# A change to a kernel

A Trainium2 kernel in raw Bass. Each change is traced through the code before it is run; then its result is given, and at the end why.

## The inputs

From the reference program:

~~~python
D_MODEL = 2048
BATCH = 1
SEQ = 512
DEPTH = 2
DEC_BATCH = 8
DEC_SEQ = 1
PAST_LEN = 2048
PAGE_SIZE = 128
HEAD_DIM = 128
H_A = D_MODEL // (2 * HEAD_DIM)
G_A = 2
R_A = H_A // G_A
CMP_BLOCK = 32
CMP_HID = 256
SEL_BLOCK = 64
N_SEL = 16
WINDOW = 512
H_B = D_MODEL // (2 * HEAD_DIM)
G_B = 2
R_B = H_B // G_B
H_IDX = 16
D_IDX = 128
TOPK_MAX = 256
D_CONV = D_MODEL
CONV_W = 3
N_BUCKETS = 32
REL_MAX_DIST = 1024
Q_BLOCK = 128
RMS_EPS = 1e-6
NEG = -1e30
SEL_FORCE = 1e4
N_ATT = (DEPTH + 1) // 2
N_CONV = DEPTH // 2
ATT_SPLIT = (H_A * HEAD_DIM,) + (G_A * HEAD_DIM,) * 6 + (3 * H_A, H_A * HEAD_DIM, H_B * HEAD_DIM, G_B * HEAD_DIM, G_B * HEAD_DIM, H_IDX * D_IDX, H_IDX, D_IDX, H_B * HEAD_DIM)
P_ATT = sum(ATT_SPLIT)
D_ATT_OUT = (H_A + H_B) * HEAD_DIM
kernel_name = 'hybrid_nsa_dsa_shortconv_decoder_step'
~~~

The reference program's inputs, by name, type and shape:

~~~text
x_prompt: float32 [1, 512, 2048]
x_sample: float32 [8, 1, 2048]
cache_nsa_cmp_k: float32 [1, 160, 128, 2, 128]
cache_nsa_cmp_v: float32 [1, 160, 128, 2, 128]
cache_nsa_slc_k: float32 [1, 160, 128, 2, 128]
cache_nsa_slc_v: float32 [1, 160, 128, 2, 128]
state_nsa_win_k: float32 [1, 8, 512, 2, 128]
state_nsa_win_v: float32 [1, 8, 512, 2, 128]
cache_dsa_k: float32 [1, 160, 128, 2, 128]
cache_dsa_v: float32 [1, 160, 128, 2, 128]
cache_dsa_idx_k: float32 [1, 160, 128, 128]
state_conv: float32 [1, 8, 2, 2048]
page_table: int32 [8, 16]
c_prompt: float32 [1, 2048]
c_sample: float32 [8, 2048]
w_ada: float32 [2, 2048, 6144]
b_ada: float32 [2, 6144]
norm_g: float32 [2, 2048]
rel_bias: float32 [32, 16]
w_in_att: float32 [1, 2048, 8360]
w_out_att: float32 [1, 2048, 2048]
cmp_pe_k: float32 [1, 32, 128]
cmp_w1_k: float32 [1, 4096, 256]
cmp_w2_k: float32 [1, 256, 128]
cmp_pe_v: float32 [1, 32, 128]
cmp_w1_v: float32 [1, 4096, 256]
cmp_w2_v: float32 [1, 256, 128]
w_in_conv: float32 [1, 2048, 8192]
conv_w: float32 [1, 3, 2048]
conv_b: float32 [1, 2048]
w_out_conv: float32 [1, 2048, 2048]
final_norm_g: float32 [2048]
~~~

## The kernel

This version passes the check below. Parts that the changes do not touch are left out, as marked.

~~~python
from contextlib import ExitStack, contextmanager
import concourse.bass as bass
from concourse import mybir
F32 = mybir.dt.float32
F32R = mybir.dt.float32r
I32 = mybir.dt.int32
ALU = mybir.AluOpType
ACT = mybir.ActivationFunctionType
AX = mybir.AxisListType.X
P = 128
D = 2048
KT = D // P
T = 512
TT = T // P
NS = 8
TC = T + NS
HC = TC // 2
C9 = 1 + NS
G = 2
NH = 8
NI = 16
PAST = 2048
PG = 16
NPOOL = 160
WIN = 512
CB = 32
NCB = PAST // CB
CH = 256
TOPK_P = 128
TOPK_S = 256
NEG = -1e30
TAKEN = -3e38
# ... lines 33 to 35 left out
QA, KC, VC, KS, VS, KW, VW, ZA, QB, KB, VB, QI, KI, ZB, GW = 0, 8, 10, 12, 14, 16, 18, 20, 28, 36, 38, 40, 56, 57, 65
# ... lines 37 to 44 left out
C_FIRST = C_S4 + C9
C_BLK = C_FIRST + 1
# ... lines 47 to 50 left out
BREV = 640
class Kernel:
    def __init__(self, nc, ctx, ins, outs):
        self.nc, self.ctx, self.i, self.o = nc, ctx, ins, outs
        self.stages, self.stage_sems = 0, []
        self.psum = ctx.enter_context(nc.psum_tensor("psum", [P, 8, 512], F32))
    def sb(self, name, shape, dt=F32, ctx=None):
        return (ctx or self.ctx).enter_context(self.nc.sbuf_tensor(name, shape, dt))
    def sem(self, name):
        handle = self.nc.alloc_semaphore(name=f"{name}_{self.stages}")
        if self.stages:
            self.stage_sems.append(handle)
        return handle
    @contextmanager
    def stage(self):
        self.stages += 1
        self.stage_sems = []
        yield
        numbers = sorted(s.num for s in self.stage_sems)
        while numbers:
            n = next((i for i in range(1, len(numbers)) if numbers[i] != numbers[0] + i), len(numbers))
            self.nc.gpsimd.sem_clear(range(numbers[0], numbers[0] + n))
            numbers = numbers[n:]
        for s in self.stage_sems:
            self.nc.release_semaphore(s)
        self.nc.all_engine_barrier()
# ... lines 77 to 82 left out
class Split:
# ... lines 84 to 97 left out
    def matmuls(self, pe, s, j, banks, ready=None):
# ... lines 99 to 108 left out
    def pair(self, pe, s, banks, ready):
        k = self.k
        for step in range(KT + 4):
            for i, kt in ((0, step), (1, step - 4)):
# ... lines 113 to 117 left out
                if i == 0:
                    sem, count = ready(kt)
# ... lines 120 to 131 left out
class Ada:
    def __init__(self, k, ctx, bank, tag):
        self.k, self.bank = k, bank
        self.rows_kept, self.turned, self.kept = (k.sem(f"ada_{n}") for n in ("rows_kept", "turned", "kept"))
        self.rows = k.sb(f"ada_rows{tag}", [P, 512], ctx=ctx)
# ... lines 137 to 147 left out
    def keep_rows(self, act, n, c, j=0, turns=0):
        act.wait_ge(self.k.w_free[n % 4], j * turns + (n // 4 + 1))
        act.wait_ge(self.turned, j + (c + 1))
        act.activation(self.rows[:, :], self.k.psum[:, self.bank, :], ACT.Copy).then_inc(self.rows_kept, 1)
# ... lines 152 to 158 left out
    def add_bias(self, dve, at, c, j=0):
# ... lines 160 to 163 left out
    def __init__(self, k, layer, ctx, hp=None, buffers=None):
        self.k, self.layer, self.hp = k, layer, hp
        self.at, self.steps = 48 * layer, 0
        self.sq_done, self.sum_mm, self.step, self.root, self.scaled, self.high, self.fin = (k.sem(f"nm{layer}_{n}") for n in ("square", "sum", "step", "root", "scaled", "high", "fin"))
# ... lines 168 to 188 left out
        for hf in range(2):
# ... lines 190 to 196 left out
        k, step, then = self.k, self.step, self.then
        v, t, rs = self.v, self.t, self.rs
        dve.wait_ge(self.sum_mm, count)
        for hf in range(2):
# ... lines 201 to 214 left out
        k, step, then, n = self.k, self.step, self.then, kts.stop - kts.start
# ... lines 216 to 240 left out
    nc, ps = k.nc, k.psum
# ... lines 242 to 371 left out
def stage_project(k):
    nc, ps = k.nc, k.psum
# ... lines 374 to 383 left out
    def rounds(eng, body, *more):
# ... lines 385 to 393 left out
    with ExitStack() as ctx:
# ... lines 395 to 400 left out
        with nc.Block() as block:
# ... lines 402 to 421 left out
            def _(pe):
# ... lines 423 to 440 left out
                def bias():
# ... lines 442 to 448 left out
            def _(act):
# ... lines 450 to 473 left out
                def copies(j):
# ... lines 475 to 478 left out
                    rows = k.bias_heads.rearrange("(h c) -> h c", c=BREV).unsqueeze(1)
# ... lines 480 to 491 left out
            def _(dve):
# ... lines 493 to 509 left out
                def bias():
# ... lines 511 to 519 left out
            def _(pool):
                def store(t, j):
# ... lines 522 to 533 left out
                    to = k.proj[t] if t >= 64 else k.proj[bass.ds(j * 4 + t, 1)].rearrange("o p c -> (o p) c")
# ... lines 535 to 547 left out
def off(i):
    return P * (i * (i + 1) // 2)
def stage_rows_and_index(k):
    nc, ps = k.nc, k.psum
    pairs = [(KC, "cmp_k"), (VC, "cmp_v"), (KS, "slc_k"), (VS, "slc_v"), (KW, "win_k"), (VW, "win_v"), (KB, "dsa_k"), (VB, "dsa_v"), (KI, "idx_k")]
    tiles = [(GW, None)] + pairs
    table_in, turned, kept = (k.sem(f"rw_{n}") for n in ("table_in", "turned", "kept"))
    tile_in, rows_out = ([k.sem(f"rw_{n}{b}") for b in range(2)] for n in ("tile_in", "out"))
    got, zero, gated, step, out, back = (k.sem(f"sq_{n}") for n in ("got", "zero", "gated", "step", "out", "back"))
    q_in, mm_done, relu_done, added, cut = [k.sem("ip_q_in0"), k.sem("ip_q_in1")], *(k.sem(f"ip_{n}") for n in ("mm", "relu", "added", "cut"))
    k_in = k.sem("ip_k_in")
    with ExitStack() as ctx:
        src = k.sb("rw_src", [P, 2, 2, TC], ctx=ctx)
        rows = k.sb("rw_rows", [P, 2, TT, 256], ctx=ctx)
# ... lines 562 to 566 left out
        def parts(name):
            return 2 if name and name != "idx_k" else 1
        with nc.Block() as block:
# ... lines 570 to 615 left out
            def _(act):
# ... lines 617 to 619 left out
                for n, (tile, name) in enumerate(tiles):
# ... lines 621 to 623 left out
                    act.wait_ge(kept, 2 * (n + 1))
                    flat = "a b (i p) g d -> p (a b i) (g d)" if width == 256 else "a b (i p) d -> p (a b i) d"
                    flat_s = "a b t g d -> (a b t) (g d)" if width == 256 else "a b t d -> (a b t) d"
                    act.dma_start(k.o[name + "_p"].rearrange(flat, p=P), rows[:, n % 2, :, 0:width]).then_inc(rows_out[n % 2], 16)
# ... lines 628 to 647 left out
            def _(dve):
                dve.memset(sc[:, :], 0.0).then_inc(added, 2)
                for n, (tile, name) in enumerate(tiles):
                    width, b = P * parts(name), 3 * (n % 2)
                    dve.wait_ge(turned, n + 1)
                    whole = ps[:, b:b + 2, :].rearrange("p b (i c) -> p (b i) c", c=256)
                    if not name:
                        dve.tensor_copy(k.gw[:, :, 0:NGA], whole[:, :, 0:NGA])
                        dve.tensor_copy(k.gw[:, :, NGA:NGW], whole[:, :, WI_ROW:WI_ROW + NI]).then_inc(kept, 1)
                        dve.tensor_copy(k.gws[:, 0:NGA], ps[0:NS, b + 2, 0:NGA])
                        dve.tensor_copy(k.gws[:, NGA:NGW], ps[0:NS, b + 2, WI_ROW:WI_ROW + NI]).then_inc(kept, 1)
# ... lines 659 to 661 left out
                    dve.tensor_copy(rows[:, n % 2, :, 0:width], whole[:, :, 0:width]).then_inc(kept, 1)
                    dve.tensor_copy(rows_s[:, n % 2, 0:width], ps[0:NS, b + 2, 0:width]).then_inc(kept, 1)
                    if n == 2:
# ... lines 665 to 669 left out
                        dve.reciprocal(k.gws[:, 0:NGA], k.gws[:, 0:NGA]).then_inc(gated, 1)
# ... lines 671 to 683 left out
                for pad, tile in ((k.qpa, QA), (k.qpb, QB)):
                    for s in range(NS):
                        at = s * 64 + s % 4 * NH
                        own = pad[:, at:at + 72].rearrange("p (g h) -> p g h", g=G)[:, :, 0:4]
                        dve.tensor_scalar(own, k.sT[:, tile:tile + NH, s].rearrange("p (g h) -> p g h", g=G), SCALE, None, ALU.mult).then_inc(step, 1)
# ... lines 689 to 691 left out
                dve.tensor_scalar(k.wsel[:, :], k.const[:, C_BD16:C_BD16 + NS], k.wi_s[:, 0:1], None, ALU.mult).then_inc(step, 1)
                dve.wait_ge(step, 1 + 2 * NH + NI)
            @block.gpsimd
            def _(pool):
# ... lines 696 to 700 left out
                for i in range(TT):
                    d = sc[:, off(i + 1) - P:off(i + 1)]
                    pool.affine_select(out=d, in_=d, compare_op=ALU.is_ge, fill=NEG, base=0, pattern=[[-1, P]], channel_multiplier=1).then_inc(cut, 1)
                pool.wait_ge(cut, TT)
                pool.wait_ge(zero, 2)
def load_pages(k, sp, cache, dst, arrived, s, first, count):
    _, pages = k.nc.values_load_multi_w_load_instructions(k.pages[0:1, bass.ds(s * PG + first, count)], engines=[sp.engine], min_val=0, max_val=NPOOL - 1,
                                                          skip_runtime_bounds_check_because="a page table holds numbers of pages of the pool only")
    for g, page in enumerate(pages):
        src = cache[0, bass.ds(page, 1)]
        src = src.rearrange("o p g d -> (o p) (g d)") if len(src.shape) == 4 else src.rearrange("o p d -> (o p) d")
        sp.dma_start(dst[:, g, :], src).then_inc(arrived, 16)
def load_w1(k, eng, which):
    eng.dma_start(k.w1[which], k.i["cmp_w1_" + which][0].rearrange("(l d) n -> d l n", d=P)).then_inc(k.w1_in[which], 16)
def stage_index_sample(k):
    nc, ps = k.nc, k.psum
    arrived = [k.sem("is_arrived0"), k.sem("is_arrived1")]
    turned, kept, used, qcopy, relu_done, summed, scored, step = (k.sem(f"is_{n}") for n in
        ("turned", "kept", "used", "qcopy", "relu", "summed", "scored", "step"))
    with ExitStack() as ctx:
        pg = k.sb("is_pages", [P, 2, PG, P], ctx=ctx)
# ... lines 722 to 725 left out
        with nc.Block() as block:
            @block.sync
            def _(sp):
                with sp.Fori(0, NS // 2) as j:
                    for b in range(2):
                        sp.wait_ge(turned, j * 8 + (4 * b + 4))
# ... lines 732 to 734 left out
            def _(pe):
                pe.sem_inc(turned, 8)
                pe.sem_inc(used, 2)
                pe.sem_inc(kept, 2)
# ... lines 739 to 743 left out
                def turn_keys(j2, s):
                    pe.wait_ge(arrived[s % 2], (j2 + s - s % 2) * (8 * PG) + 16 * PG)
                    for c in range(4):
                        pe.wait_ge(kept, j2 * 4 + (4 * s + c + 1))
                        for g in range(4):
                            mm = pe.transpose(ps[:, 5 + c % 2, g * P:(g + 1) * P], pg[:, s % 2, c * 4 + g, :], k.ident)
                        mm.then_inc(turned, 1)
                def add_logits(j2, s):
                    pe.wait_ge(qcopy, j2 + (s + 1))
                    pe.wait_ge(kept, j2 * 4 + (4 * s + 6))
# ... lines 754 to 757 left out
                with pe.Fori(0, NS // 2 - 1) as j:
# ... lines 759 to 767 left out
                pe.matmul(ps[0:NS, 4, 0:1], k.wsel[:, :], rl[:, PAST:PAST + 1], start=True, stop=True).then_inc(scored, 1)
            @block.scalar
            def _(act):
                with act.Fori(0, NS // 2) as j:
                    for b in range(2):
                        act.wait_ge(turned, j * 8 + (4 * b + 4))
                        load_pages(k, act, k.i["cache_dsa_idx_k"], pg[:, b, 8:16], arrived[b], j * 2 + b, 8, 8)
                act.wait_ge(used, NS + 2)
                act.wait_ge(summed, 1)
                for c in range(4):
                    nc.scalar.activation(rl[:, c * 512:(c + 1) * 512], ps[:, c, :], ACT.Relu).then_inc(relu_done, 1)
                nc.scalar.activation(rl[:, PAST:PAST + 1], ps[:, 4, 0:1], ACT.Relu).then_inc(relu_done, 1)
            @block.vector
            def _(dve):
                with dve.Fori(0, NS // 2) as j:
                    for b in range(2):
                        dve.wait_ge(used, j * 2 + (b + 1))
                        dve.tensor_copy(qs[:, b, :], k.qpi[:, bass.ds(j * 256 + b * P, P)]).then_inc(qcopy, 1)
                        for c in range(4):
                            dve.wait_ge(turned, j * 8 + (8 + 4 * b + c + 1))
                            dve.tensor_copy(kt[:, b, c * 512:(c + 1) * 512], ps[:, 5 + c % 2, :]).then_inc(kept, 1)
                dve.wait_ge(scored, 1)
# ... lines 790 to 936 stand in the diff
                        at = j2 * (2 * W * rounds) + 2 * W * (rounds * n + q)
                        for i, (sc, b) in enumerate(scores):
                            dve.wait_ge(picked, at + (i + 1))
                            settle(k, dve)
                            dve.max(b, sc).then_inc(picked, 1)
                        for i, (sc, b) in enumerate(scores):
# ... lines 943 to 975 stand in the diff
    PHASES = [(kind, 0) for kind in KINDS] + [(kind, 1) for kind in VALUES]
    INFO = {"slc": (0, PG, "cache_nsa_slc_k", "cache_nsa_slc_v", KS, "slc_v_s", 1),
            "win": (0, WIN // P, "state_nsa_win_k", "state_nsa_win_v", KW, "win_v_s", 2),
            "dsa": (1, PG, "cache_dsa_k", "cache_dsa_v", KB, "dsa_v_s", None)}
    vnew_in, turned, kept, used, padded, vused, o_kept, o_turned, added = (
        k.sem("at_" + n) for n in ("vnew", "turned", "kept", "used", "padded", "vused", "o_kept", "o_turned", "added"))
    top, maxed, top_all, shifted, topped, exped, summed, sum_all, rated, prob, diag, pt_mm, placed = (
        {kind: k.sem(f"at_{n}_{kind}") for kind in KINDS}
        for n in ("top", "maxed", "top_all", "shifted", "topped", "exp", "summed", "sum_all", "rated", "prob", "diag", "pt", "placed"))
    cs_mm, cs_step, cs_exp, cs_grouped, cs_out, cs_kept = (k.sem(f"cs_{n}") for n in ("mm", "step", "exp", "grouped", "out", "ct_kept"))
    SLOTS = 8
    arrived = [k.sem(f"at_arrived{b}") for b in range(SLOTS)]
    fills = [(kind, kv, f) for kind, kv in PHASES for f in range(NS * INFO[kind][1] // 8)]
    fill_of = {what: n for n, what in enumerate(fills)}
    shows, seen = [], [0] * SLOTS
    for n, (kind, _, _) in enumerate(fills):
        seen[n % SLOTS] += 16 * (2 if kind == "win" else 8)
        shows.append(seen[n % SLOTS])
    chunk0, run0, total, runs_all = {}, {}, 0, 0
    for kind in KINDS:
        chunk0[kind] = total
# ... lines 997 to 1000 left out
    MISC, OUT = {"slc": 2, "dsa": 7, "win": 7}, {"slc": 0, "dsa": 5, "win": 1}
    CS_STEPS = 14
    with ExitStack() as ctx:
        more = k.sb("at_slots", [P, SLOTS - 4, 2048], ctx=ctx)
        kt = k.sb("at_kt", [P, 2, G, PAST], ctx=ctx)
        p = k.sb("at_p", [P, 2, 512], ctx=ctx)
        pts_all = k.sb("at_pts", [P, NS, PG, 32], ctx=ctx)
        pts_win = k.sb("at_ptw", [P, NS, WIN // P, 32], ctx=ctx)
        pns = k.sb("at_pns", [NS, 2, NS, 32], ctx=ctx)
        vnew = k.sb("at_vn", [NS, len(KINDS), 256], ctx=ctx)
        o = k.sb("at_o", [P, 2, 256], ctx=ctx)
        st = k.sb("at_st", [P, len(KINDS), 4, 2], ctx=ctx)
        tops = k.sb("at_tops", [2, 4, 32], ctx=ctx)
        pn = k.sb("at_pn", [32, len(KINDS), 2], ctx=ctx)
        pd = k.sb("at_pd", [32, len(KINDS), 2, NS], ctx=ctx)
        cs_p, cs_pt = p[0:NS * NH, 0, 0:2 * NCB].rearrange("r (a n) -> r a n", a=2), p[:, 1, 0:NS * NH]
        cs_st = k.sb("cs_stat", [NS * NH, 4], ctx=ctx)
        best = k.sb("cs_best", [NS * G, 8], ctx=ctx)
# ... lines 1019 to 1029 left out
        def fill(eng, n):
            if n >= SLOTS:
                kind, kv, f = fills[n - SLOTS]
                if kv == 0:
                    eng.wait_ge(turned, chunk0[kind] + 4 * f + 4)
                else:
                    eng.wait_ge(vused, run0[kind] + (2 * f + 2 if kind == "win" else f + 1))
            kind, kv, f = fills[n]
            name = INFO[kind][2 + kv]
            if kind == "win":
                for i in range(2):
                    eng.dma_start(slot(n)[:, 4 * i:4 * i + 4, :], k.i[name][0, 2 * f + i].rearrange("(n p) g d -> p n (g d)", p=P)).then_inc(arrived[n % SLOTS], 16)
            else:
                load_pages(k, eng, k.i[name], slot(n), arrived[n % SLOTS], f // 2, f % 2 * 8, 8)
        with nc.Block() as block:
# ... lines 1045 to 1060 left out
            def _(pe):
                def start_new(kind):
                    mixer, ktile = INFO[kind][0], INFO[kind][4]
                    qp, to = (k.qpa, k.qpb)[mixer], ps[0:32, MISC[kind], :]
# ... lines 1065 to 1071 left out
                def start_logits(kind):
# ... lines 1073 to 1075 left out
                    to = logits(kind)
# ... lines 1077 to 1087 left out
                def add_selection():
                    to = logits("slc")
# ... lines 1090 to 1101 left out
                def compressed_groups():
                    pe.wait_ge(cs_step, 5)
                    pe.matmul(ps[0:NS * G, 6, 0:NCB], k.const[0:NS * NH, C_R16:C_R16 + NS * G], cs_p[:, 0, :], start=True, stop=True).then_inc(cs_grouped, 1)
                def compressed_outputs():
                    pe.wait_ge(cs_step, 8)
                    pe.transpose(ps[:, 5, 0:NS * NH], cs_p[:, :, :].rearrange("r a n -> r (a n)"), k.ident[0:NS * NH, 0:NS * NH]).then_inc(cs_out, 1)
# ... lines 1108 to 1113 left out
                def turn_keys(kind, s):
                    npg = INFO[kind][1]
                    for c in range(npg // 2):
# ... lines 1117 to 1119 left out
                        if at == 0:
                            pe.wait_ge(arrived[n % SLOTS], shows[n])
                        if q >= 2:
                            pe.wait_ge(kept, q - 1)
# ... lines 1124 to 1126 left out
                        mm.then_inc(turned, 1)
                def add_logits(kind, s):
                    qp, W, npg = (k.qpa, k.qpb)[INFO[kind][0]], width(kind), INFO[kind][1]
                    pe.wait_ge(kept, chunk0[kind] + (s + 1) * (npg // 2))
# ... lines 1131 to 1134 left out
                def turn_tops(kind):
                    pe.wait_ge(top[kind], 2)
                    pe.transpose(ps[0:2, MISC[kind], 8:8 + P], st[:, KINDS.index(kind), 0, :], k.ident).then_inc(maxed[kind], 1)
                def spread_tops(kind):
                    pe.wait_ge(top_all[kind], 1)
                    pe.matmul(ps[:, MISC[kind], 140:142], tops[:, :, :].rearrange("a c r -> a (c r)"), k.const[0:2, C_ID:C_ID + 2], start=True, stop=True).then_inc(shifted[kind], 1)
                def add_sums(kind):
                    pe.wait_ge(summed[kind], 1)
                    pe.matmul(ps[:, MISC[kind], 144:146], k.const[:, C_SUM:C_SUM + P], st[:, KINDS.index(kind), 2, :], start=True, stop=True).then_inc(sum_all[kind], 1)
                def turn_probabilities(kind):
                    pe.wait_ge(prob[kind], 2)
                    to = logits(kind)
# ... lines 1147 to 1154 left out
                def add_values(kind, s):
# ... lines 1156 to 1159 left out
                    to = ps[:, 3 + v % 2, 0:256]
# ... lines 1161 to 1258 left out
            def _(dve):
# ... lines 1260 to 1323 left out
                def sums(kind):
# ... lines 1325 to 1352 left out
                def keep_out(kind, s):
                    v = VALUES.index(kind) * NS + s
                    dve.wait_ge(vused, run0[kind] + (s + 1) * (1 if kind == "win" else 2))
                    if v >= 2:
                        dve.wait_ge(o_turned, v - 1)
                    dve.tensor_copy(o[:, s % 2, :], ps[:, 3 + v % 2, 0:256]).then_inc(o_kept, 1)
                def add_out(kind):
                    i, mixer = KINDS.index(kind), INFO[kind][0]
                    dve.wait_ge(o_turned, (VALUES.index(kind) + 1) * NS)
                    for g in range(G):
                        def heads(t):
                            return t.rearrange("p (s h) -> p s h", h=NH)[:, :, g * 4:(g + 1) * 4]
                        own, to = heads(ps[:, OUT[kind], g * NS * NH:(g + 1) * NS * NH]), heads(k.oS[:, mixer, :])
# ... lines 1366 to 1418 left out
def prompt_programs(k, mixer, buffers, before=None):
    nc, ps = k.nc, k.psum
# ... lines 1421 to 1427 left out
    SL = 4
    names = ("in0", "in1", "in2", "in3", "scaled", "qk", "added", "neg", "exp", "recip", "prob", "turned", "kept", "pv", "head", "fin",
             "cqk", "cstep", "csub", "cexp", "cprob", "cturned", "ckept", "cmask", "vc")
    sems = [k.sem("pa_" + n + "AB"[mixer]) for n in names]
    in0, in1, in2, in3, scaled, qk, added, neg, exped, recip, prob, turned, kept, pv, head, fin, cqk, cstep, csub, cexp, cprob, cturned, ckept, cmask_set, vc_out = sems
    arrived = [in0, in1, in2, in3]
# ... lines 1434 to 1545 left out
    def vector(dve):
        def logits(g, t):
# ... lines 1548 to 1553 left out
            bias = ht[:, r % SL, T - n:T]
# ... lines 1555 to 1650 left out
def stage_attend_prompt(k):
    nc = k.nc
    with ExitStack() as ctx:
# ... lines 1654 to 1668 left out
        done, first = prompt_programs(k, 0, buffers)
        _, second = prompt_programs(k, 1, buffers, done)
# ... lines 1671 to 1691 left out
class Out:
# ... lines 1693 to 1695 left out
        self.freed, self.step, self.fin, self.y_high, self.y_low, self.squared, self.summed = (k.sem(f"ou_{n}") for n in ("freed", "step", "fin", "y_high", "y_low", "squared", "summed"))
        self.y_in = [k.sem(f"ou_y_in{b}") for b in range(self.Y)]
        self.t = k.sb(f"ou_t{layer}", [P, 2, NS], ctx=ctx)
    def load_y(self, sp, kt, stored=None):
# ... lines 1700 to 1725 left out
        for hf in range(2):
# ... lines 1727 to 1752 left out
    def updates(self, dve, between=None):
        k, sp_, t0, layer, t_ = self.k, self.sp_, self.t0, self.layer, self.t
        sums = self.norm.sq
        def update(s, j=0):
# ... lines 1757 to 1766 left out
        def add(s, j=0):
# ... lines 1768 to 1828 left out
def stage_conv(k):
    nc, ps = k.nc, k.psum
    state_in, turned, st_kept, zeroed, cu_turned, cu_kept, stored = (k.sem("cv_" + n) for n in ("state_in", "turned", "st_kept", "zeroed", "cu_turned", "cu_kept", "out"))
    freed = [k.sem(f"cv_freed{s}") for s in range(4)]
    step, ydone, zstep = k.sem("cv_step"), k.sem("cv_y"), k.sem("cv_zstep")
# ... lines 1834 to 1838 left out
    with ExitStack() as ctx:
        stT = k.sb("cv_st", [P, KT, 2 * NS], ctx=ctx)
        parts = k.sb("cv_parts", [P, 4, TC], ctx=ctx)
# ... lines 1842 to 1847 left out
        last = Norm(k, 2, None, None, k.norm_buffers)
        out = Out(k, 1, ctx, sp_, 4 * KT, last, k.y_ring)
        sn = k.y_ring[:, :, :].rearrange("p y c -> p (y c)")[0:2 * NS, 0:D]
        rows = parts[:, :, :].rearrange("p b c -> p (b c)")[0:2 + NS, 0:D]
        rows_s = k.y_ring[:, :, :].rearrange("p y c -> p (y c)")[0:NS, 0:D]
        with nc.Block() as block:
# ... lines 1854 to 1922 left out
            def _(act):
                act.dma_start(sn, k.i["state_conv"][0].rearrange("s w d -> (s w) d")).then_inc(state_in, 16)
                act.dma_start(k.o["conv_s"][0, :, 0], k.i["state_conv"][0, :, 1]).then_inc(stored, 16)
                def channels(j, b, first=False, last=False):
# ... lines 1927 to 1945 left out
                    nc.scalar.activation(e[:, :], e[:, :], ACT.Copy, bias=1.0).then_inc(zstep, 1)
# ... lines 1947 to 1949 left out
                act.wait_ge(turned, 1)
# ... lines 1951 to 1970 left out
            def _(dve):
                N = 8
                def channels(j, b, first=False, after=lambda: None):
# ... lines 1974 to 1987 left out
                    dve.tensor_copy(cu[:, bass.ds(j + b, 1), 0:2].rearrange("p o c -> p (o c)"), u[:, T:T + 2]).then_inc(step, 1)
                    dve.tensor_copy(cu[:, bass.ds(j + b, 1), 2:2 + NS].rearrange("p o c -> p (o c)"), us).then_inc(step, 1)
# ... lines 1990 to 2001 left out
                    dve.reciprocal(e[:, :], e[:, :]).then_inc(zrecip, 1)
# ... lines 2003 to 2027 left out
                def keep_rows():
                    dve.wait_ge(cu_turned, 1)
                    dve.tensor_copy(rows, ps[0:2 + NS, 4:8, :].rearrange("p b c -> p (b c)")).then_inc(cu_kept, 1)
                out.updates(dve, keep_rows)
                last.stats(dve, 1, 4)
                for kt in range(KT):
                    dve.scalar_tensor_tensor(out=k.xT[:, kt, :], in0=k.xT[:, kt, :], scalar=k.vT[:, 128 + kt:129 + kt], in1=last.rs[:, :], op0=ALU.mult, op1=ALU.mult).then_inc(f_fin, 1)
                dve.wait_ge(f_fin, KT)
def build(nc, ins, outs):
    with ExitStack() as ctx:
        k = Kernel(nc, ctx, ins, outs)
        k.const = k.sb("const", [P, C_ALL])
        k.ident = k.const[:, C_ID:C_ID + P]
# ... lines 2041 to 2048 left out
        k.vcmp_rows = k.dram("vcmp_rows", [G, 16, P])
        k.proj = k.dram("proj", [NTILES, P, TC])
        k.y_rows = k.dram("y_rows", [KT, P, TC])
        k.gate_rows = k.dram("gate_rows", [NS, NGW])
        k.w_free = [k.sem(f"w_free{s}") for s in range(4)]
        k.y_out = [k.sem(f"y_out{b}") for b in range(2)]
        k.w_in = [k.sem(f"w_in{s}") for s in range(4)]
        k.w1_in = {which: k.sem("w1_in_" + which) for which in "kv"}
        k.stored = [k.sem(f"pj_stored{s}") for s in range(4)]
        k.s_gated, k.s_ones, k.s_sig = (k.sem(n) for n in ("gated", "ones_set", "sigmoid"))
        k.settled = {e.engine: k.sem(f"settled_{n}") for n, e in (("pe", nc.tensor), ("dve", nc.vector), ("pool", nc.gpsimd))}
        k.ring = 0
        with ExitStack() as layer0:
            k.pages = k.sb("pages", [1, P], I32, ctx=layer0)
            k.table = k.sb("table", [32, 2 * NH], ctx=layer0)
            k.gw = k.sb("gw", [P, TT, NGW], ctx=layer0)
            k.gws = k.sb("gws", [NS, NGW], ctx=layer0)
            with ExitStack() as projecting:
                k.split_buffers("0", projecting)
                k.c32 = k.sb("c32", [P, KT, 32], ctx=projecting)
                with k.stage():
                    stage_front(k)
                with k.stage():
                    stage_project(k)
            k.hot = k.sb("hot", [32, O_ALL - T], ctx=layer0)
            k.sT = k.sb("sT", [P, GW, NS], ctx=layer0)
            k.qpa, k.qpb = k.sb("qpa", [P, NS * G * 32 + 32], ctx=layer0), k.sb("qpb", [P, NS * G * 32 + 32], ctx=layer0)
            k.ga_s, k.wi_s = k.sb("ga_s", [NS * NH, 3], ctx=layer0), k.sb("wi_s", [P, 1], ctx=layer0)
            k.ga_4 = k.sb("ga_4", [P, 2, 3], ctx=layer0)
            k.wsel = k.sb("wsel", [P, NS], ctx=layer0)
            k.mask = k.sb("mask", [P, off(TT)], ctx=layer0)
            k.oS = k.sb("oS", [P, 2, NS * NH], ctx=layer0)
            k.kcmp, k.vcmp = k.sb("kcmp", [P, NS + 1, P], ctx=layer0), k.sb("vcmp", [P, NS + 1, P], ctx=layer0)
            with ExitStack() as sample:
                k.mask_s = k.sb("mask_s", [NS, PAST + 1], ctx=sample)
                k.hct = k.sb("hct", [P, CH], ctx=sample)
                k.msel = k.sb("msel", [NS * G, 33], ctx=sample)
                k.tabs = k.sb("tabs", [32, 2, NS * NH], ctx=sample)
                with ExitStack() as compressing:
                    k.w1 = {"k": k.w[:, :, :].rearrange("p s (l n) -> p (s l) n", n=CH), "v": k.sb("w1_v", [P, CB, CH], ctx=compressing)[:, :, :]}
                    with ExitStack() as indexing:
                        k.qpi = k.sb("qpi", [P, NS * P], ctx=indexing)
                        k.zeros = k.sb("zeros", [P, P], ctx=indexing)
                        with k.stage():
                            stage_rows_and_index(k)
# ... lines 2094 to 2102 stand in the diff
                stage_attend_prompt(k)
        with ExitStack() as closing:
            k.split_buffers("1", closing)
            k.norm_buffers = Norm.buffers(k, closing, 3)
            k.y_ring = k.sb("y_ring", [P, 5, TC], ctx=closing)
            with k.stage():
                stage_out(k)
            with k.stage():
                stage_conv(k)
OUTS = [("y_p", (1, T, D)), ("y_s", (NS, 1, D))]
for _n in ("cmp_k", "cmp_v", "slc_k", "slc_v", "win_k", "win_v", "dsa_k", "dsa_v"):
    OUTS += [(_n + "_p", (1, 1, T, G, P)), (_n + "_s", (1, NS, WIN if _n[:3] == "win" else 1, G, P))]
OUTS += [("idx_k_p", (1, 1, T, P)), ("idx_k_s", (1, NS, 1, P)), ("conv_p", (1, 1, 2, D)), ("conv_s", (1, NS, 2, D))]
def shape_constants():
    import numpy as np
    c = np.zeros((P, C_ALL), np.float32)
    c[:, C_ID:C_ID + P] = np.eye(P)
    for row in range(NS * NH):
        c[row, C_BD8 + row // NH] = 1
        c[row, C_R16 + row // 4] = 1
        c[row // 4, C_RT + row] = 1
# ... lines 2124 to 2127 left out
    for row in range(P):
        c[row, C_BD16 + row // NI] = 1
        c[row, C_FIRST] = row % 32 == 0
        c[row, C_SUM + np.arange(P)] = np.arange(P) % 32 == row % 32
        c[row, C_OWN + np.arange(2 * NS)] = np.arange(2 * NS) % NS == np.arange(2 * NS) // NS * 4 + row % 32 // NH
        c[row, C_BLK + (row % 32) // 16 * NCB + row % 16] = 1
# ... lines 2134 to 2138 left out
    hot[bucket(PAST - np.arange(PAST + 1)), T + O_S + np.arange(PAST + 1)] = 1
    hot[bucket(PAST - (CB * np.arange(NCB) + CB - 1)), T + O_C + np.arange(NCB)] = 1
    return {"const": c, "hot": hot}
# ... lines 2142 to 2156 left out
~~~

## The check

Each version is built for the chip and then run in the instruction-level simulator with its race detector on. The run must end, and the outputs must be finite and agree with the reference within bounds. A version can fail by a data race, a semaphore race, a deadlock, NaN or inf, wrong values, a read of memory that it has not written, or a refusal by the build. The simulator fills memory that was never written with NaN and refuses most reads of bytes that still belong to an earlier tile.

## Change 1, to the kernel above

~~~diff
--- before.py
+++ after.py
@@ -790,147 +790,182 @@
                 dve.tensor_copy(sc[:, 0:PAST], ps[0:NS, 0:4, :].rearrange("p b c -> p (b c)"))
                 dve.tensor_copy(sc[:, PAST:PAST + 1], ps[0:NS, 4, 0:1]).then_inc(step, 2)
                 dve.wait_ge(step, 2)
-def stage_compress(k, which):
+def stage_compress(k):
     nc, ps = k.nc, k.psum
-    names = ("cz_w", "cz_prompt", "cz_pe", "cz_pe_mm", "cz_pe_kept", "cz_turned", "cz_kept", "cz_picked_p", "cz_picked_s", "cz_hid", "cz_x", "cz_exp",
-             "cz_act", "cz_step", "cz_hid_turned", "cz_hid_kept", "cz_out", "cz_done", "cz_arrived0", "cz_arrived1", "cz_parts", "cz_parts_kept")
-    sems = [k.sem(n) for n in names]
-    w_got, prompt_in, pe_turned, pe_mm, pe_kept, turned, kept, picked_p, picked_s, hid, x_done, exp_done, act_done, step, hid_turned, hid_kept, out_mm, done, arr0, arr1, parts, parts_kept = sems
+    names = ("w", "prompt", "pe_turned", "pe_kept", "parts", "parts_kept", "pe_mm", "bias", "turned", "kept", "picked_p", "picked_s", "hid", "x", "exp",
+             "act", "step", "hid_turned", "hid_kept", "out", "done", "arrived0", "arrived1")
+    sems = [k.sem("cz_" + n) for n in names]
+    w_got, prompt_in, pe_turned, pe_kept, parts, parts_kept, pe_mm, bias, turned, kept, picked_p, picked_s, hid, x_done, exp_done, act_done, step, hid_turned, hid_kept, out_mm, done, arr0, arr1 = sems
     arrived = [arr0, arr1]
-    keys = which == "k"
-    dst = k.kcmp if keys else k.vcmp
+    KINDS = "kv"
+    LAST = 2 * NS + 1
+    def kind_of(n):
+        return KINDS[n] if n < 2 else KINDS[(n - 2) // NS]
     with ExitStack() as ctx:
-        w1 = k.w1[which]
-        w2 = k.sb("cz_w2" + which, [P, 2, P], ctx=ctx)
-        pe_n = k.sb("cz_pen" + which, [CB, P], ctx=ctx)
-        pe_t = k.sb("cz_pet" + which, [P, CB], ctx=ctx)
-        pe_b = k.sb("cz_peb" + which, [P, CH], ctx=ctx)
-        pg = k.sb("cz_pg" + which, [P, 2, PG // 2, 256], ctx=ctx)
-        xt = k.sb("cz_xt" + which, [P, 2, G, PAST], ctx=ctx)
-        x = k.sb("cz_x" + which, [P, CH], ctx=ctx)
-        e = k.sb("cz_e" + which, [P, CH], ctx=ctx)
-        hc = k.sb("cz_hc" + which, [P, CH], ctx=ctx)
-        best = k.sb("cz_best" + which, [P, TT, 8], ctx=ctx)
+        w2 = k.sb("cz_w2", [P, 2, 2, P], ctx=ctx)
+        pe_n = k.sb("cz_pen", [CB, 2, P], ctx=ctx)
+        pe_t = k.sb("cz_pet", [P, 2, CB], ctx=ctx)
+        pe_b = k.sb("cz_peb", [P, 2, CH], ctx=ctx)
+        sums = k.sb("cz_sums", [P, 2, 2 * CH], ctx=ctx)
+        pg = k.sb("cz_pg", [P, 2, PG // 2, 256], ctx=ctx)
+        xt = k.sb("cz_xt", [P, 2, G, PAST], ctx=ctx)
+        x = k.sb("cz_x", [P, CH], ctx=ctx)
+        e = k.sb("cz_e", [P, CH], ctx=ctx)
+        hc = k.sb("cz_hc", [P, CH], ctx=ctx)
+        best = k.sb("cz_best", [P, TT, 8], ctx=ctx)
         with nc.Block() as block:
             @block.sync
             def _(sp):
-                sp.dma_start(pe_n[:, :], k.i["cmp_pe_" + which][0]).then_inc(w_got, 16)
-                sp.dma_start(w2[:, :, :], k.i["cmp_w2_" + which][0].rearrange("(c d) n -> d c n", d=P)).then_inc(w_got, 16)
-                t = KC if keys else VC
-                sp.dma_start(xt[:, 1, 0, 0:G * T].rearrange("p (g c) -> p g c", g=G), k.proj[t:t + 2, :, 0:T].rearrange("g p c -> p g c")).then_inc(prompt_in, 16)
-                with sp.Fori(0, NS) as s:
-                    for hf in range(2):
-                        sp.wait_ge(turned, s * 8 + (4 * hf + 4))
-                        load_pages(k, sp, k.i["cache_nsa_cmp_" + which], pg[:, hf], arrived[hf], s, hf * (PG // 2), PG // 2)
+                for i, which in enumerate(KINDS):
+                    sp.dma_start(pe_n[:, i, :], k.i["cmp_pe_" + which][0]).then_inc(w_got, 16)
+                    sp.dma_start(w2[:, i, :, :], k.i["cmp_w2_" + which][0].rearrange("(c d) n -> d c n", d=P)).then_inc(w_got, 16)
+                for i, t in enumerate((KC, VC)):
+                    sp.dma_start(xt[:, 1, i, 0:G * T].rearrange("p (g c) -> p g c", g=G), k.proj[t:t + 2, :, 0:T].rearrange("g p c -> p g c")).then_inc(prompt_in, 16)
+                for i, which in enumerate(KINDS):
+                    with sp.Fori(0, NS) as s:
+                        for hf in range(2):
+                            sp.wait_ge(turned, s * 8 + (8 * NS * i + 4 * hf + 4))
+                            load_pages(k, sp, k.i["cache_nsa_cmp_" + which], pg[:, hf], arrived[hf], s, hf * (PG // 2), PG // 2)
             @block.tensor
             def _(pe):
                 pe.sem_inc(turned, 8)
                 pe.sem_inc(kept, 2)
-                pe.wait_ge(w_got, 32)
-                pe.wait_ge(k.w1_in[which], 16)
-                pe.transpose(ps[:, 6, 0:CB], pe_n[:, :], k.ident[0:CB, 0:CB]).then_inc(pe_turned, 1)
+                pe.wait_ge(w_got, 64)
+                for i in range(2):
+                    mm = pe.transpose(ps[:, 6, i * CB:(i + 1) * CB], pe_n[:, i, :], k.ident[0:CB, 0:CB])
+                mm.then_inc(pe_turned, 1)
                 pe.wait_ge(pe_kept, 1)
-                for l in range(CB):
-                    a = l % 4
-                    mm = pe.matmul(ps[32 * a:32 * a + 32, 2, 0:CH], pe_t[:, l:l + 1].broadcast_to([P, 32]), w1[:, l, :], start=(l < 4), stop=(l >= CB - 4))
-                mm.then_inc(parts, 1)
-                pe.wait_ge(prompt_in, 16)
-                for l in range(CB):
-                    a = l % 4
-                    blocks = xt[:, 1, 0, 0:G * T].rearrange("p (n l) -> p n l", l=CB)[:, :, l]
-                    mm = pe.matmul(ps[32 * a:32 * a + 32, 3, 0:CH], blocks, w1[:, l, :], start=(l < 4), stop=(l >= CB - 4))
-                mm.then_inc(parts, 1)
-                def hidden(b):
+                pe.wait_ge(prompt_in, 32)
+                for i, which in enumerate(KINDS):
+                    pe.wait_ge(k.w1_in[which], 16)
                     for l in range(CB):
-                        rows = xt[:, b, :, :].rearrange("p g (n l) -> p (g n) l", l=CB)[:, :, l]
-                        mm = pe.matmul(ps[:, b, 0:CH], rows, w1[:, l, :], start=(l == 0), stop=(l == CB - 1))
-                    mm.then_inc(hid, 1)
-                def second(j2, n):
+                        a = l % 4
+                        pe.matmul(ps[32 * a:32 * a + 32, 2, i * CH:(i + 1) * CH], pe_t[:, i, l:l + 1].broadcast_to([P, 32]), k.w1[which][:, l, :], start=(l < 4), stop=(l >= CB - 4))
+                    for l in range(CB):
+                        a = l % 4
+                        blocks = xt[:, 1, i, 0:G * T].rearrange("p (n l) -> p n l", l=CB)[:, :, l]
+                        mm = pe.matmul(ps[32 * a:32 * a + 32, 3, i * CH:(i + 1) * CH], blocks, k.w1[which][:, l, :], start=(l < 4), stop=(l >= CB - 4))
+                    mm.then_inc(parts, 1)
+                def hidden_rows(m, l, which):
+                    rows = xt[:, m % 2, :, :].rearrange("p g (n l) -> p (g n) l", l=CB)[:, :, l]
+                    return pe.matmul(ps[:, m % 2, 0:CH], rows, k.w1[which][:, l, :], start=(l == 0), stop=(l == CB - 1))
+                def turn_hidden(j2, n):
                     pe.wait_ge(act_done, j2 + (n + 1))
                     for c in range(2):
                         mm = pe.transpose(ps[:, 6, c * P:(c + 1) * P], hc[:, c * P:(c + 1) * P], k.ident)
                     mm.then_inc(hid_turned, 1)
+                def second(j2, n):
+                    i = KINDS.index(kind_of(n))
                     pe.wait_ge(hid_kept, j2 + (n + 1))
                     for c in range(2):
-                        if keys:
-                            mm = pe.matmul(ps[:, 7, 0:P], w2[:, c, :], k.hct[:, c * P:(c + 1) * P], start=(c == 0), stop=(c == 1))
+                        if i == 0:
+                            mm = pe.matmul(ps[:, 7, 0:P], w2[:, i, c, :], k.hct[:, c * P:(c + 1) * P], start=(c == 0), stop=(c == 1))
                         else:
-                            mm = pe.matmul(ps[:, 7, 0:P], k.hct[:, c * P:(c + 1) * P], w2[:, c, :], start=(c == 0), stop=(c == 1))
+                            mm = pe.matmul(ps[:, 7, 0:P], k.hct[:, c * P:(c + 1) * P], w2[:, i, c, :], start=(c == 0), stop=(c == 1))
                     mm.then_inc(out_mm, 1)
-                def turn_rows(j2, s):
-                    for hf in range(2):
-                        pe.wait_ge(arrived[hf], j2 * (8 * 16) + 8 * 16 * (s + 1))
-                        for c in range(4):
-                            pe.wait_ge(kept, j2 * 8 + (8 * s + 4 * hf + c + 1))
-                            for g in range(G):
-                                for q in range(2):
-                                    mm = pe.transpose(ps[:, 4 + c % 2, g * 256 + q * P:g * 256 + (q + 1) * P], pg[:, hf, 2 * c + q, g * P:(g + 1) * P], k.ident)
-                            mm.then_inc(turned, 1)
-                def unit(j2, n, last=False):
+                def turn_rows(j2, m, c8):
+                    hf, c = c8 // 4, c8 % 4
+                    if c == 0:
+                        pe.wait_ge(arrived[hf], j2 * (8 * 16) + 8 * 16 * (m + 1))
+                    pe.wait_ge(kept, j2 * 8 + (8 * m + c8 + 1))
+                    for g in range(G):
+                        for q in range(2):
+                            mm = pe.transpose(ps[:, 4 + c % 2, g * 256 + q * P:g * 256 + (q + 1) * P], pg[:, hf, 2 * c + q, g * P:(g + 1) * P], k.ident)
+                    mm.then_inc(turned, 1)
+                TURN = {3: 2, 8: 3, 13: 4, 17: 5, 22: 6, 26: 7}
+                def unit(j2, m, last=False):
                     if not last:
-                        turn_rows(j2, n)
-                    second(j2, n - 1)
-                    pe.wait_ge(kept, j2 * 8 + (8 * n + 2))
-                    hidden((n - 1) % 2)
-                turn_rows(0, 0)
+                        turn_rows(j2, m, 0)
+                        turn_rows(j2, m, 1)
+                    pe.wait_ge(kept, j2 * 8 + (8 * m + 2))
+                    for l in range(CB):
+                        mm = hidden_rows(m - 1, l, kind_of(m + 1))
+                        if l in TURN and not last:
+                            turn_rows(j2, m, TURN[l])
+                        if l == 19:
+                            turn_hidden(j2, m)
+                        if l == 24:
+                            second(j2, m)
+                    mm.then_inc(hid, 1)
+                for c8 in range(4):
+                    turn_rows(0, 0, c8)
                 pe.wait_ge(parts_kept, 2)
-                pe.matmul(ps[:, 2, CH:2 * CH], k.const[:, C_FIRST:C_FIRST + 1].broadcast_to([P, P]), x[:, :], start=True, stop=True).then_inc(pe_mm, 1)
-                pe.matmul(ps[:, 1, 0:CH], k.const[:, C_BLK:C_BLK + P], e[:, :], start=True, stop=True).then_inc(hid, 1)
+                pe.matmul(ps[:, 2, :], k.const[:, C_FIRST:C_FIRST + 1].broadcast_to([P, P]), sums[:, 0, :], start=True, stop=True).then_inc(pe_mm, 1)
+                for i in range(2):
+                    mm = pe.matmul(ps[:, 1, i * CH:(i + 1) * CH], k.const[:, C_BLK:C_BLK + P], sums[:, 1, i * CH:(i + 1) * CH], start=True, stop=True)
+                mm.then_inc(hid, 2)
+                for c8 in range(4, 8):
+                    turn_rows(0, 0, c8)
+                turn_hidden(0, 0)
+                second(0, 0)
+                unit(0, 1)
                 with pe.Fori(0, NS // 2 - 1) as j:
-                    for n in (1, 2):
-                        unit(j * 2, n)
-                unit(0, NS - 1)
-                unit(0, NS, last=True)
-                second(0, NS)
+                    for m in (2, 3):
+                        unit(j * 2, m)
+                for m in (NS, NS + 1):
+                    unit(0, m)
+                with pe.Fori(0, NS // 2 - 1) as j:
+                    for m in (NS + 2, NS + 3):
+                        unit(j * 2, m)
+                unit(0, 2 * NS, last=True)
+                turn_hidden(0, LAST)
+                second(0, LAST)
             @block.scalar
             def _(act):
                 def copy(o, i):
                     return nc.scalar.activation(o, i, ACT.Copy)
-                def keep_rows(j2, s, banks):
+                def keep_rows(j2, m, banks):
                     for c in banks:
-                        act.wait_ge(turned, j2 * 8 + (8 * s + c + 9))
-                        copy(xt[:, s % 2, :, c * 256:(c + 1) * 256], ps[:, 4 + c % 2, :].rearrange("p (g q) -> p g q", g=G)).then_inc(kept, 1)
+                        act.wait_ge(turned, j2 * 8 + (8 * m + c + 9))
+                        copy(xt[:, m % 2, :, c * 256:(c + 1) * 256], ps[:, 4 + c % 2, :].rearrange("p (g q) -> p g q", g=G)).then_inc(kept, 1)
                 def exp(j2, n):
                     act.wait_ge(x_done, j2 + (n + 1))
                     nc.scalar.activation(e[:, :], x[:, :], ACT.Exp, scale=-1.0).then_inc(exp_done, 1)
                 def keep_hidden(j2, n):
                     act.wait_ge(hid_turned, j2 + (n + 1))
                     copy(k.hct[:, :], ps[:, 6, 0:CH]).then_inc(hid_kept, 1)
-                def unit(j2, n):
-                    act.wait_ge(hid, j2 + n)
-                    keep_rows(j2, n, range(2))
-                    exp(j2, n - 1)
-                    keep_rows(j2, n, range(2, 8))
-                    keep_hidden(j2, n - 1)
+                def unit(j2, m):
+                    act.wait_ge(hid, j2 + (m + 1))
+                    keep_rows(j2, m, range(2))
+                    exp(j2, m)
+                    keep_rows(j2, m, range(2, 6))
+                    keep_hidden(j2, m)
+                    keep_rows(j2, m, range(6, 8))
                 act.wait_ge(pe_turned, 1)
-                copy(pe_t[:, :], ps[:, 6, 0:CB]).then_inc(pe_kept, 1)
-                act.wait_ge(parts, 1)
-                copy(x[:, :], ps[:, 2, 0:CH]).then_inc(parts_kept, 1)
+                copy(pe_t[:, :, :], ps[:, 6, 0:2 * CB].rearrange("p (i l) -> p i l", i=2)).then_inc(pe_kept, 1)
                 act.wait_ge(parts, 2)
-                copy(e[:, :], ps[:, 3, 0:CH]).then_inc(parts_kept, 1)
-                keep_rows(0, 0, range(8))
-                with act.Fori(0, NS // 2 - 1) as j:
-                    for n in (1, 2):
-                        unit(j * 2, n)
-                unit(0, NS - 1)
-                for n in (NS - 1, NS):
+                for b in range(2):
+                    copy(sums[:, b, :], ps[:, 2 + b, :]).then_inc(parts_kept, 1)
+                keep_rows(0, 0, range(6))
+                exp(0, 0)
+                keep_rows(0, 0, range(6, 8))
+                keep_hidden(0, 0)
+                unit(0, 1)
+                with act.Fori(0, NS - 1) as j:
+                    for m in (2, 3):
+                        unit(j * 2, m)
+                for n in (2 * NS, LAST):
                     exp(0, n)
                     keep_hidden(0, n)
             @block.vector
             def _(dve):
                 def silu(j2, n):
-                    base = j2 * 2 + (2 * n + 1)
+                    i, base = KINDS.index(kind_of(n)), j2 * 2 + (2 * n + 1)
+                    hidden = ps[:, 1, n * CH:(n + 1) * CH] if n < 2 else ps[:, n % 2, 0:CH]
                     dve.wait_ge(hid, j2 + (n + 1))
-                    dve.tensor_tensor(x[:, :], ps[:, (n - 1) % 2, 0:CH], pe_b[:, :], ALU.add).then_inc(x_done, 1)
+                    dve.tensor_tensor(x[:, :], hidden, pe_b[:, i, :], ALU.add).then_inc(x_done, 1)
                     dve.wait_ge(exp_done, j2 + (n + 1))
                     dve.tensor_scalar(e[:, :], e[:, :], 1.0, None, ALU.add).then_inc(step, 1)
+                    dve.wait_ge(step, base)
+                    dve.reciprocal(e[:, :], e[:, :]).then_inc(step, 1)
                     dve.wait_ge(step, base + 1)
-                    dve.reciprocal(e[:, :], e[:, :]).then_inc(step, 1)
-                    dve.wait_ge(step, base + 2)
                     dve.tensor_tensor(hc[:, :], x[:, :], e[:, :], ALU.mult).then_inc(act_done, 1)
                 def keep_out(j2, n):
+                    dst = k.kcmp if kind_of(n) == "k" else k.vcmp
                     dve.wait_ge(out_mm, j2 + (n + 1))
-                    dve.tensor_copy(dst[:, bass.ds(j2 + n, 1), :].rearrange("p o c -> p (o c)"), ps[:, 7, 0:P]).then_inc(done, 1)
+                    at = j2 + max((n - 2) % NS, 0) + 1 if n >= 2 else 0
+                    to = dst[:, at, :] if n < 2 else dst[:, bass.ds(at, 1), :].rearrange("p o c -> p (o c)")
+                    dve.tensor_copy(to, ps[:, 7, 0:P]).then_inc(done, 1)
                 def pick(j2, n, scores, rounds, picked):
                     W = len(scores)
                     for q in range(rounds):
@@ -943,33 +978,37 @@
                             dve.wait_ge(picked, at + (W + i + 1))
                             settle(k, dve)
                             dve.match_replace(sc, b, sc, TAKEN).then_inc(picked, 1)
-                ROUNDS_S = TOPK_S // 8 // NS
                 sample = [(k.mask_s[:, :], best[0:NS, TT - 1, :])]
                 prompt = [(k.mask[:, off(i):off(i + 1)], best[:, i - 1, :]) for i in range(1, TT)]
-                if keys:
-                    picks = [(sample, ROUNDS_S - 1, picked_s)]
-                else:
-                    picks = [(prompt, TOPK_P // 8 // NS, picked_p), (sample, 1, picked_s)]
+                picks = [(prompt, TOPK_P // 8 // (2 * NS), picked_p), (sample, TOPK_S // 8 // (2 * NS), picked_s)]
+                def unit(j2, n):
+                    silu(j2, n)
+                    for what in picks:
+                        pick(j2, n - 1, *what)
+                    keep_out(j2, n)
                 for scores, _, picked in picks:
                     dve.sem_inc(picked, len(scores))
                 dve.wait_ge(pe_mm, 1)
-                dve.tensor_copy(pe_b[:, :], ps[:, 2, CH:2 * CH]).then_inc(step, 1)
-                dve.wait_ge(step, 1)
+                dve.tensor_copy(pe_b[:, :, :], ps[:, 2, :].rearrange("p (i c) -> p i c", i=2)).then_inc(bias, 1)
+                dve.wait_ge(bias, 1)
+                silu(0, 0)
+                keep_out(0, 0)
+                unit(0, 1)
                 with dve.Fori(0, NS // 2) as j:
-                    for n in range(2):
-                        silu(j * 2, n)
-                        for what in picks:
-                            pick(j * 2, n, *what)
-                        keep_out(j * 2, n)
-                silu(0, NS)
-                keep_out(0, NS)
+                    for n in (2, 3):
+                        unit(j * 2, n)
+                with dve.Fori(0, NS // 2 - 1) as j:
+                    for n in (NS + 2, NS + 3):
+                        unit(j * 2, n)
+                unit(0, LAST - 1)
+                silu(0, LAST)
+                keep_out(0, LAST)
                 for scores, rounds, picked in picks:
-                    dve.wait_ge(picked, len(scores) * (2 * rounds * NS + 1))
-                if not keys:
-                    dve.tensor_scalar(k.mask_s[:, :], k.mask_s[:, :], TAKEN, NEG, ALU.not_equal, ALU.mult).then_inc(done, 1)
-                    dve.memset(k.mask[:, off(0):off(1)], 0.0)
-                    dve.tensor_scalar(k.mask[:, off(1):off(TT)], k.mask[:, off(1):off(TT)], TAKEN, NEG, ALU.not_equal, ALU.mult).then_inc(done, 1)
-                dve.wait_ge(done, NS + 1 if keys else NS + 3)
+                    dve.wait_ge(picked, len(scores) * (2 * rounds * 2 * NS + 1))
+                dve.tensor_scalar(k.mask_s[:, :], k.mask_s[:, :], TAKEN, NEG, ALU.not_equal, ALU.mult).then_inc(done, 1)
+                dve.memset(k.mask[:, off(0):off(1)], 0.0)
+                dve.tensor_scalar(k.mask[:, off(1):off(TT)], k.mask[:, off(1):off(TT)], TAKEN, NEG, ALU.not_equal, ALU.mult).then_inc(done, 1)
+                dve.wait_ge(done, LAST + 3)
 def stage_attend_samples(k):
     nc, ps = k.nc, k.psum
     KINDS, VALUES = ("win", "slc", "dsa"), ("slc", "win", "dsa")
@@ -2094,9 +2133,7 @@
                         with k.stage():
                             stage_index_sample(k)
                     with k.stage():
-                        stage_compress(k, "k")
-                    with k.stage():
-                        stage_compress(k, "v")
+                        stage_compress(k)
                 with k.stage():
                     stage_attend_samples(k)
             with k.stage():
~~~

### Trace

1. Hunk by hunk.
- The `stage_compress(k)` header merges the two stages. There are 23 semaphores; `KINDS="kv"`, `LAST=17`.
- Tiles: `w2`, `pe_n`, `pe_t` and `pe_b` double, `sums` is new, the rest keep their size.
- SP: four weight DMAs, two prompt DMAs into `xt[:,1,i]`, two page loops.
- PE: bias and prompt parts for both kinds (banks 2, 3, 1). `unit` interleaves row transposes (banks 4/5), hidden transposes (6) and `second` (7) into the 32-step hidden group (bank 0/1).
- ACT: `unit` reordered, seven loop trips.
- DVE: `silu` and `keep_out` over 18 items and `pick` over 16, with a new `bias` semaphore.
- Second hunk: 256 picks redistributed, final waits changed. `build`: one stage call instead of two.

2. Indices. Item n is 0,1 for the k and v prompts, 2..9 for k samples, 10..17 for v samples. PE `unit(m)` computes rows m-1 with `kind_of(m + 1)`, item m+1. The calls are m=1; a loop with m=2,3 plus 0,2,4 (2..7); 8, 9; a loop 10..15; then 16.
- m=8 gives `kind_of(9)`=k, rows 7. m=9 gives `kind_of(10)`=v, rows 8, the first v sample.
- `second` uses `kind_of(m)`: m=1 is v, 9 is k, 10 is v. In the loops m=2,3 stay k and 10,11 stay v, and their hidden kinds (3,4 and 11,12) never cross the border.
- ACT `Fori(0, NS - 1)` with m=2,3 covers 2..15. DVE covers 1, 2..9, 10..15, 16, 17. All three streams agree.

3. Is the right PSUM bank read? `hidden_rows(m - 1...)` writes bank (m-1)%2, and `silu` reads `n % 2` with n=m+1, the same parity. Items 0 and 1 sit in bank 1 at columns 0 and 256; unit 1 writes bank 0. Unit 2 writes bank 1, which needs `silu(1)` finished: `turn_hidden(0,1)` inside unit 1 waits `act_done` 2. In general unit m overwrites item m-1, and unit m-1 waited `act_done` m. During unit m, DVE reads item m in bank m%2, the other bank, so there is no collision.

4. Do interleaved transposes destroy the open hidden group? The Trainium skill's PSUM page says a first matmul clears bits over its own 2 KiB bank only. Banks 4, 5, 6 and 7 are touched inside, never the group's own. In bank 2 the i=0 group over columns 0..255 ends before the i=1 group starts in each quadrant, and clearing removes bits, not data. Bank 3 is the same. The two bank-1 matmuls are single `start=True, stop=True`. The 512-column matmul into bank 2 fills exactly one bank, after `parts_kept` 2, when ACT has copied both.

5. Startup, for a deadlock. SP waits `turned` 4 and 8; `pe.sem_inc(turned, 8)` supplies both. PE: `w_got` 64 (four DMAs), transposes, `pe_kept`, `prompt_in` 32, `w1_in` for both kinds. No removed line loads w1, so that load lies in an earlier, unprinted part. `parts` reaches 2, then `turn_rows(0,0,0..3)`: c8=3 waits `kept` 4, two copies beyond the seeded 2. ACT waits `parts` 2 before its copies, and PE has already posted it. Then come `parts_kept`, `hid` += 2, and c8=4..7; c8=7 waits `kept` 8, meaning six copies, exactly `keep_rows(0, 0, range(6))` issued before `exp(0,0)`. That exp needs `x_done` 1, from DVE after `pe_mm` and `hid` 1. Copies 6 and 7 follow, then `keep_hidden(0,0)`, which PE's `second(0,0)` waits for. No cycle.

6. Middle trip, m=5. PE turns c0 (wait `kept` 41) and c1 (42), then waits 42: 2+40, all rows of 4. ACT `unit` waits `hid` 6, posted at the end of unit 4 (2+4). It copies c0,c1, runs exp(5), then c2..c5. PE turns c2,c3,c4,c5 at l=3,8,13,17; c5 needs c3 kept, so ACT is never behind a later PE step. At l=19 `turn_hidden` waits `act_done` 6: DVE `silu(5)` needs exp(5), already ahead on ACT. At l=22 c6 waits c4's copy, issued before `keep_hidden`. At l=24 `second` waits `hid_kept` 6: ACT reaches it after c5. At l=26 c7 needs c5 kept. ACT's c6,c7 then finish. The order closes.

7. Last trip. Unit 16 waits `kept` 130: 2+128. It performs `turn_hidden(16)` and `second(16)` regardless of `last`, and posts `hid` 18. ACT's tail runs exp and keep for 16 and 17. `silu(17)` waits `hid` 18, `turn_hidden(0, LAST)` waits `act_done` 18. `arrived` reaches 2048 per half, 128*16, matching the last row's wait.

8. Buffer reuse.
- `xt` slot 1 holds the prompt; rows 1 overwrite it after `hid` 2, posted behind the prompt matmuls. Rows m wait `hid` m+1, i.e. item m, rows m-2 in the same slot.
- `hc`: `silu(n+1)` follows `keep_out(n)`, which waits `out_mm` n+1, behind `turn_hidden(n)`.
- `k.hct`: `keep_hidden(n)` waits `hid_turned` n+1, issued after `second(n-1)`; the TensorE page states matmuls complete in program order.
- Bank 6: `second(n)` waits `hid_kept` before the next turn.
- Bank 7: `second(n)` depends on `act_done` n+1, which DVE issues after `keep_out(n-1)`, and that page set calls VectorE's queue strict FIFO.
- `pg` refill waits `turned` 8m+4hf+4, with 8 seeded, so the previous half is turned.
- `e`: `exp(n+1)` waits `x_done`, behind the multiply on DVE.

9. DVE counts. `step`: two per item, base 2n+1, waits 2n+1 and 2n+2; the former extra increment moved to `bias`. Picks: `pick(j2, n - 1)` for n=1..16 gives 16 calls. Sample rounds 256//8//16=2, so 32 rounds of 8 = 256. Prompt rounds 1, 16 of 8 = 128. Final waits: 1*(64+1)=65 and 3*(32+1)=99; increments 1+64 and 3+96. `done`: 18+2=20=`LAST + 3`. `settle` is left out; it was already called in `pick`.

10. `keep_out` slots: n=0,1 give slot 0 of kcmp, vcmp. n=2,3 give 1,2 plus j2 up to 6, so 8. n=10: 8%8=0, slot 1; 15 gives 6; 16 gives 14%8=6, slot 7; 17 gives slot 8. Every slot of both tiles is written once.

11. Space. The new stage holds 2048+1024+256+2048+4096+16384+32768+3072+128=61824 bytes per partition, with `w1_v` 32768 also live: 94592. `stage_attend_samples`, inside the same outer `sample` scope with `w1_v` freed, already opens 32768+32768+4096+16384+4096+2048+3072+2048=97280 and more. The growth therefore fits.

12. Weighing. No count, bank or slot disagrees. The riskiest new access is the hidden accumulation overwriting bank 1 in unit 2 while the prompt items still need it; `pe.wait_ge(act_done, j2 + (n + 1))` in unit 1 closes it. Residual doubt lies in the unprinted `settle` and w1 loads. The forecast is that the version passes.

Verdict before the run: it passes the check (chance of passing: 88 in 100).

### Result

The version passed the check. It also gave the right result on a Trainium2 chip.

## Why change 1 passed

A near version failed with a data race:

~~~text
PsumBankConflict: PSUM bank conflict (core 0): DVE READ(psum) and the earlier PE WRITE(psum) both use PSUM bank 1, partitions 0-31, and nothing orders them: the earlier instruction is PE instruction #7427 and engine DVE is only synchronized with PE instructions through #7426.
Prior Instruction I-7415 :  PE Matmult out=[dt.float32@psum_set+768:[[4096, 128], [1, 256]]] in=[dt.float32@cz_sums_set+768:[[1024, 128], [1, 256]], dt.float32@const_set+298:[[570, 128], [1, 128]]] start_tensor_calc=True stop_tensor_calc=True tile_size=(128, 128) tile_position=(0, 0)  update:S[cz_hid_5]++1
[cut]
~~~

From that version to this one:

~~~diff
--- before.py
+++ after.py
@@ -893,5 +893,6 @@
                 pe.matmul(ps[:, 2, :], k.const[:, C_FIRST:C_FIRST + 1].broadcast_to([P, P]), sums[:, 0, :], start=True, stop=True).then_inc(pe_mm, 1)
                 for i in range(2):
-                    pe.matmul(ps[:, 1, i * CH:(i + 1) * CH], k.const[:, C_BLK:C_BLK + P], sums[:, 1, i * CH:(i + 1) * CH], start=True, stop=True).then_inc(hid, 1)
+                    mm = pe.matmul(ps[:, 1, i * CH:(i + 1) * CH], k.const[:, C_BLK:C_BLK + P], sums[:, 1, i * CH:(i + 1) * CH], start=True, stop=True)
+                mm.then_inc(hid, 2)
                 for c8 in range(4, 8):
                     turn_rows(0, 0, c8)
~~~

The tightest place is the start. Both prompt items' hidden sums go to PSUM bank 1: `ps[:, 1, i * CH:(i + 1) * CH]`, columns 0–255 for i=0 and 256–511 for i=1. DVE's `silu(0, 0)` waits only `hid` 1, then reads `ps[:, 1, 0:CH]`.

In this version the increment hangs on the last matmul alone: `mm.then_inc(hid, 2)`. Any value of 1 or more therefore means both matmuls have completed, since the TensorE page has matmuls complete in program order.

The near version put `.then_inc(hid, 1)` on each. `hid` reached 1 after the i=0 matmul, and DVE could read bank 1 while PE still wrote the other half. Its message fits: the PE write starts at element 768, that is bank 1 (512) plus 256, the i=1 matmul, and DVE "is only synchronized with PE instructions through #7426", one before #7427. The DVE reader is cut off; likely the `tensor_tensor` add of `silu(0, 0)`.

Disjoint columns do not help. The PSUM page's rule is to guard by bank × quadrant, and it reports `PSUM_COLLISION` even at disjoint columns. What the near version would do on a chip: not run.

Later items alternate between banks 0 and 1, with `act_done` waits before each bank is rewritten.

The trace in hindsight. The forecast was right. Step 5 came nearest to the real risk: it notes "`hid` += 2" and that DVE goes on after "`hid` 1", but does not say that one increment on the second matmul keeps DVE off bank 1 until both have finished. Step 3's bank argument covers `unit` from m=1 on, and step 12 names unit 2's overwrite as riskiest, closed by `act_done` 2; that closure holds. Steps 3 and 4 place the startup pair in bank 1 and check its accumulate flags, but no step asks whether DVE could read the bank between its two writes. Steps 5 and 9 rested on left-out lines: the w1 loads and `settle`. The pass settles both doubts for this version.

To carry over. When a change packs two matmul results into one PSUM bank and quadrant and another engine reads the first, check that the reader's wait can be met only after the last write there, or that PE waits for the reader before that write, columns notwithstanding.
